# A change to a kernel

A Trainium2 kernel in Tile. Each change is traced through the code before it is run; then its result is given, and at the end why.

## The inputs

From the reference program:

~~~python
D_MODEL = 1024
BATCH = 1
SEQ = 128
DEPTH = 2
DEC_BATCH = 1
DEC_SEQ = 256
PAST_LEN = 128
GRID_W = 64
NA_HEADS = 8
NA_DH = 64
NA_ROWS = 8
NA_COLS = 16
NA_QCOL_BLOCK = 16
NA_KCOL_BLOCK = 32
DIFF_HEADS = 4
DIFF_DH = 64
RET_HEADS = 8
RET_DH = 64
RET_CHUNK = 128
LRU_WIDTH = 512
LRU_BLOCKS = 8
LRU_CONV = 4
LRU_C = 8.0
N_BRANCH = 4
BRANCH_W = 512
D_FF = 4 * D_MODEL
ROPE_BASE = 10000.0
QUERY_BLOCK = 128
EPS = 1e-6
NEG_INF = -1e30
NA_W = NA_HEADS * NA_DH
DIFF_QK_W = 2 * DIFF_HEADS * DIFF_DH
DIFF_V_W = DIFF_HEADS * 2 * DIFF_DH
RET_W = RET_HEADS * RET_DH
IN_WIDTHS = (NA_W, NA_W, NA_W, DIFF_QK_W, DIFF_QK_W, DIFF_V_W, RET_W, RET_W, RET_W, RET_W, LRU_WIDTH, LRU_WIDTH, N_BRANCH * D_MODEL)
IN_WIDTH = sum(IN_WIDTHS)
kernel_name = "hybrid_flow_backbone_ctx_prefix_step"
~~~

The reference program's inputs, by name, type and shape:

~~~text
x_prompt: float32 [1, 128, 1024]
x_sample: float32 [1, 256, 1024]
cache_na_k: float32 [1, 2, 8, 128, 64]
cache_na_v: float32 [1, 2, 8, 128, 64]
cache_diff_k: float32 [1, 2, 2, 4, 128, 64]
cache_diff_v: float32 [1, 2, 4, 128, 128]
state_ret_fwd: float32 [1, 2, 8, 64, 64]
state_ret_bwd: float32 [1, 2, 8, 64, 64]
state_lru_fwd: float32 [1, 2, 512]
state_lru_bwd: float32 [1, 2, 512]
c: float32 [1, 1024]
c_ctx: float32 [1024]
ada_w: float32 [2, 1024, 6144]
ada_b: float32 [2, 6144]
norm_mix_pre: float32 [2, 1024]
norm_mix_post: float32 [2, 1024]
norm_ffn_pre: float32 [2, 1024]
norm_ffn_post: float32 [2, 1024]
w_in: float32 [2, 1024, 10240]
na_rpb: float32 [2, 8, 15, 31]
diff_lq1: float32 [2, 64]
diff_lk1: float32 [2, 64]
diff_lq2: float32 [2, 64]
diff_lk2: float32 [2, 64]
diff_norm: float32 [2, 128]
ret_theta_fwd: float32 [2, 8]
ret_theta_bwd: float32 [2, 8]
ret_norm: float32 [2, 512]
lru_conv_w: float32 [2, 4, 512]
lru_conv_b: float32 [2, 512]
lru_wa_fwd: float32 [2, 8, 64, 64]
lru_ba_fwd: float32 [2, 512]
lru_wx_fwd: float32 [2, 8, 64, 64]
lru_bx_fwd: float32 [2, 512]
lru_lam_fwd: float32 [2, 512]
lru_wa_bwd: float32 [2, 8, 64, 64]
lru_ba_bwd: float32 [2, 512]
lru_wx_bwd: float32 [2, 8, 64, 64]
lru_bx_bwd: float32 [2, 512]
lru_lam_bwd: float32 [2, 512]
w_branch: float32 [2, 4, 512, 1024]
w_out: float32 [2, 1024, 1024]
mlp_w1: float32 [2, 1024, 4096]
mlp_w2: float32 [2, 4096, 1024]
~~~

## The kernel

This version passes the check below. Parts that the changes do not touch are left out, as marked.

~~~python
import math
from contextlib import ExitStack
import numpy as np
import concourse.bass as bass
import concourse.tile as tile
from concourse import mybir
from concourse._compat import with_exitstack
F32 = mybir.dt.float32
F32R = mybir.dt.float32r
AF = mybir.ActivationFunctionType
ALU = mybir.AluOpType
PSUM = bass.MemoryType.PSUM
DRAM = bass.MemoryType.DRAM
DEPTH = 2
D = 1024
KT = D // 128
NTOK = 384
# ... lines 18 to 21 left out
R_MIX, R_FFN, R_CB, R_CW, R_BAF, R_BXF, R_LF, R_BAB, R_BXB, R_LB, R_SF, R_SB, R_RN, R_DN, R_END = (
# ... lines 23 to 49 left out
class Clock:
    HOP = dict(PE=0.1, ACT=0.14, DVE=0.2, POOL=0.06, SP=0.0)
    def __init__(self):
        self.eng = dict(PE=0.0, ACT=0.0, DVE=0.0, POOL=0.0, SP=0.0, Q=0.0, DMA=0.0)
        self.read = {}
        self.ready, self.used, self.slots, self.by, self.free_at, self.parts = {}, {}, {}, {}, {}, {}
    def alloc(self, t, tag, bufs):
        live = self.slots.setdefault(tag, [])
# ... lines 58 to 76 left out
    def at(self, needs):
        return max((x if isinstance(x, float) else self.when(x, "") for x in needs), default=0.0)
# ... lines 79 to 82 left out
    def note(self, eng, cost, outs, ins, dma=0.0):
# ... lines 84 to 93 left out
        self.eng[eng] = e
# ... lines 95 to 114 left out
        self.clock, self.raw, self.key = clock, raw, key
# ... lines 116 to 149 left out
            return n / 600 * (aps[0].shape[0] / 128 if "tile_position" in k else 1)
# ... lines 151 to 156 left out
def run(gen):
    for _ in gen:
        pass
@with_exitstack
def hybrid_flow_kernel(ctx: ExitStack, tc: tile.TileContext, I, O):
    nc = tc.nc
    cp = ctx.enter_context(tc.tile_pool(name="cp", bufs=1))
    wp = ctx.enter_context(tc.tile_pool(name="wp", bufs=1))
    sp = ctx.enter_context(tc.tile_pool(name="sp", bufs=1))
    ps = ctx.enter_context(tc.tile_pool(name="ps", bufs=1, space=PSUM))
    dp = ctx.enter_context(tc.tile_pool(name="dp", bufs=1, space=DRAM))
    ctx.enter_context(tc.manual_schedule())
    clock = Clock()
    ACT, DVE, POOL = (Engine(clock, e, k) for e, k in ((nc.scalar, "ACT"), (nc.vector, "DVE"), (nc.gpsimd, "POOL")))
    PE, SP = Engine(clock, nc.tensor, "PE"), Engine(clock, nc.sync, "SP")
    act, dve, pool, mm = ACT.activation, DVE, POOL, PE.matmul
    BUFS = {"raw": 2, "wh": 3, "wl": 3}
    def wtile(shape, dt, tag):
        return clock.alloc(wp.tile(shape, dt, tag=tag, name=tag, bufs=BUFS[tag]), tag, BUFS[tag])
    def stile(shape, tag, bufs, dt=F32):
        return clock.alloc(sp.tile(shape, dt, tag=tag, name=tag, bufs=bufs), tag, bufs)
# ... lines 178 to 181 left out
    def half():
        return stile([128, 512], "half", 6)
    def big():
        return stile([128, 1024], "big", 4)
    def small(n, tag="small", bufs=24):
        return stile([128, n], tag, bufs)
    NB = dict(y=6, mm=2)
    def bank(tag="y"):
        return clock.alloc(ps.tile([128, 512], F32, tag=tag, name=tag, bufs=NB[tag]), tag, NB[tag])
# ... lines 191 to 199 left out
    def load_x_tile(l, t):
        x = big()
        SP.dma_start(x, x_src(l, t))
        return x
    ada0 = []
    for t, tag, n in ((wp, "raw", 2), (wp, "raw", 2), (sp, "hh", 1), (sp, "hl", 1)):
        ada0.append(clock.alloc(t.tile([128, 3072 if t is sp else 2048], F32, tag=tag, name=tag, bufs=n), tag, n))
    ada0 = [b[:, c:c + 1024] for b in ada0 for c in range(0, b.shape[1], 1024)]
    def load_ada0(h, k):
        src = I["ada_w"][0, k * 128:(k + 1) * 128, 0:2048].rearrange("p (c h x) -> p h c x", c=2, h=2)[:, h]
        if h and 4 <= k < 7:
            b = [stile([128, 512], "v", 6) for _ in range(2)]
            for c in range(2):
                SP.dma_start(b[c], src[:, c])
            return b
        if h:
            b = stile([128, 1024], "sbd", 1) if k == 7 else wtile([128, 1024], F32, "wh" if k < 2 else "wl")
        else:
            b = ada0[k]
        SP.dma_start(b.rearrange("p (c x) -> p c x", c=2), src)
        return [b[:, 0:512], b[:, 512:1024]]
    def stage_mix_row(eng, r, l):
        eng.dma_start(r[R_MIX:R_MIX + 8], I["norm_mix_pre"][l].rearrange("(r c) -> r c", c=128))
    ada0_cols = [[load_ada0(0, 0)], []]
    ACT.dma_start(rp[0:8], I["c_ctx"].rearrange("(r c) -> r c", c=128))
    ACT.dma_start(rp[8:16], I["c"].rearrange("o (r c) -> (o r) c", c=128))
    ACT.dma_start(ident, I["const"][:, C_ID:C_ID + 128])
    ada0_cols[0].extend(load_ada0(0, k) for k in range(1, 4))
    X = [load_x_tile(0, 0)]
    ada0_cols[0].extend(load_ada0(0, k) for k in range(4, KT))
    rows0 = big()
    br0, R0 = rows0[:, 0:512], rows0[:, 512:1024]
    dve.memset(rows0, 0.0)
    stage_mix_row(POOL, row0, 0)
    for c in range(2):
        src = I["ada_b"][0, c * 1024:(c + 1) * 1024].rearrange("(h u x) -> u h x", h=2, u=2)
        for q in range(2):
            r = 64 * c + q
            POOL.dma_start(br0[r:r + 33:32].rearrange("u (h x) -> u h x", h=2), src)
    def transpose(out, in_, n=128):
        PE.transpose(out, in_, ident[0:n, 0:n])
    condT = cp.tile([128, KT, 32], F32, name="condT")
    dve.memset(condT, 0.0)
    acc0, pt = bank("mm"), bank("mm")
    transpose(pt[:, 0:16], rp[0:16], 16)
    th = small(16)
    act(th, pt[:, 0:16], AF.Tanh, scale=0.5)
# ... lines 247 to 252 stand in the diff
        v = small(n)
        dve.tensor_scalar(v, ss, 1.0 / width, EPS, op0=ALU.mult, op1=ALU.add)
        r = small(n)
        pool.tensor_tensor(r, v, mhalf[:, 0:n], op=ALU.pow)
        return r
    xscr = dp.tile([NTOK, D], F32, name="xscr")
    gscr = {(l, g): dp.tile([2, D], F32, name=f"gscr{l}{g}") for l in range(DEPTH) for g in (1, 2)}
    def stage_rows(l):
        r = rowt[l] = tmp()[0:R_END, 0:128] if l else row0
        for i, (n, row, cnt) in enumerate((("norm_ffn_pre", R_FFN, 8), ("lru_conv_b", R_CB, 4),
                            ("lru_conv_w", R_CW, 16), ("lru_ba_fwd", R_BAF, 4), ("lru_bx_fwd", R_BXF, 4),
# ... lines 264 to 266 left out
            s = I[n]
            s = s[0, l] if n.startswith("state") else s[l]
# ... lines 269 to 272 left out
            (SP if l else POOL).dma_start(r[row:row + cnt], s)
            if i % 2:
                yield
        if l:
            stage_mix_row(SP, r, l)
    rowt = {0: row0}
    def turn_rows(l, p, a=0, b=R_END):
        r, pp = rowt[l], pps[l]
        transpose(p[:, 0:b], r[0:b], b)
        act(pp[:, a:b], p[:, a:b], AF.Copy)
        e = min(b, 16)
        dve.tensor_scalar(pp[:, a:e], pp[:, a:e], math.sqrt(D), None, op0=ALU.mult)
    def stage_params():
# ... lines 286 to 289 left out
        for d, n in enumerate(("ret_theta_fwd", "ret_theta_bwd")):
            s = I[n]
            yield
            SP.dma_start(thv[:, :, d], bass.AP(tensor=s.tensor, offset=s.offset, ap=[[0, 128], [8, 2], [1, 8]]))
        dl = half().rearrange("p (i l c) -> p i l c", i=4, l=2)
        for i, n in enumerate(("diff_lq1", "diff_lk1", "diff_lq2", "diff_lk2")):
            s = I[n]
# ... lines 297 to 335 left out
        for c in (-0.25, 1.0 / 3.0, -0.5, 1.0):
            dve.tensor_mul(po, po, y)
            dve.tensor_scalar(po, po, c, None, op0=ALU.add)
# ... lines 339 to 341 left out
        lp = cp.tile([128, 48], F32, name="lp")
# ... lines 343 to 348 left out
        for l in range(DEPTH):
            for c in range(2):
                dve.tensor_mul(junk, dl[:, 2 * c, l], dl[:, 2 * c + 1, l])
                dve.tensor_reduce(e2[:, 2 * l + c:2 * l + c + 1], junk, mybir.AxisListType.X, ALU.add)
        pool.tensor_tensor(e2, ec[:, 0:4], e2, op=ALU.pow)
        yield (e2,)
        for l in range(DEPTH):
            pp = pps[l]
            li = 0.8 - 0.6 * math.exp(-0.3 * l)
            nlam = cp.tile([128, 1], F32, name=f"nlam{l}")
            dve.tensor_sub(nlam, e2[:, 2 * l + 1:2 * l + 2], e2[:, 2 * l:2 * l + 1])
            dve.tensor_scalar(nlam, nlam, -li, None, op0=ALU.add)
            hb = cp.tile([128, 24], F32, name=f"hb{l}")
            dve.tensor_scalar(hb, pp[:, R_BAF:R_BAF + 24], 0.5, None, op0=ALU.mult)
            dn = cp.tile([128, 1], F32, name=f"dn{l}")
            dve.tensor_scalar(dn, pp[:, R_DN:R_DN + 1], 1.0 - li, None, op0=ALU.mult)
            rn = cp.tile([128, 4], F32, name=f"rn{l}")
            dve.tensor_scalar(rn, pp[:, R_RN:R_RN + 4], 0.5, None, op0=ALU.mult)
            lg = lp[:, 16 * l:16 * l + 16].rearrange("p (d h) -> p d h", d=2)
            lgc = cp.tile([128, 2, 4], F32, name=f"lgc{l}")
            dve.tensor_copy(lgc[0:64], lg[0:64, :, 0::2])
            dve.tensor_copy(lgc[64:128], lg[64:128, :, 1::2])
            nlb = cp.tile([128, 8], F32, name=f"nlb{l}")
            dve.tensor_scalar(nlb, lg[:, 1], -1.0, None, op0=ALU.mult)
            zt = cp.tile([128, 8, 2], F32, name=f"zt{l}")
            for d, col in enumerate((C_ZF, C_ZB)):
                dve.tensor_scalar(zt[:, :, d], lg[:, d], cst[:, col:col + 1], None, op0=ALU.mult)
            act(zt, zt, AF.Exp)
            LP[l].update(nlam=nlam, hb=hb, dn=dn, rn=rn, lg=lg, nlb=nlb, lgc=lgc, zt=zt,
                         kl=lp[:, 32 + 8 * l:40 + 8 * l].rearrange("p (d j) -> p d j", d=2))
            yield
    loads = []
# ... lines 381 to 390 stand in the diff
            ld["pieces"].append(dict(load=ld, sl=sl, dims=dims, fn=fn, pre=pre, op=None, whole=False, home=None, late=False))
        loads.append(ld)
    def issue_loads(n):
        while state["load"] < min(n, len(loads)):
            i = state["load"]
            if i >= BUFS["raw"] and loads[i - BUFS["raw"]]["left"]:
                break
            ld = loads[i]
            raw = wtile([128, 2048], F32, "raw")
            ld["raw"] = ld["view"](raw)
            SP.dma_start(ld["raw"], ld["src"])
            state["load"] += 1
    def split(hi, lo, s, idle=None):
        t, n = clock.eng, _size(s)
        if t["DVE"] + n / 1920 + n / 960 < t["ACT"] + n / 1200:
# ... lines 406 to 408 left out
        r = clock.at((hi,))
        if idle is not None and max(t["POOL"], r) + 0.1 + n / 470 + idle < max(t["DVE"], r) + 0.07 + n / 960:
            pool.tensor_tensor(lo, s, hi, op=ALU.subtract)
        else:
            dve.tensor_sub(lo, s, hi)
# ... lines 414 to 417 left out
    def home_bia():
        b = [stile([128, 640], "bia", 4, F32R)[:, 0:512] for _ in range(4)]
        return b[0:2], b[2:4]
    def home_sbd():
        return [[b[:, 0:512], b[:, 512:1024]] for b in (stile([128, 1024], "sbd", 1, F32R), stile([128, 1024], "big", 4, F32R))]
    def home_256(tags):
        def home():
            return [[stile([128, 392], t, n, F32R)[:, 0:256] for _ in range(4)] for t, n in tags]
        return home
    HOMES = [None, home_256((("setA_q", 4), ("setA_k", 4))), home_256((("setB_x", 4), ("setB_g", 4))),
             home_256((("acc", 8), ("acc", 8)))]
    def mark_first(pieces):
        for i, pc in enumerate(pieces):
            pc["home"], pc["late"] = HOMES[i], i > 0
    def ahead(i):
# ... lines 433 to 439 stand in the diff
            p = stream[state["split"]]
            ld = p["load"]
            if ld["raw"] is None:
                issue_loads(state["load"] + 1)
                if ld["raw"] is None:
                    break
            if p["sl"] is not None:
                s = p["sl"](ld["raw"])
                if p["home"]:
                    hi, lo = p["home"]()
                    for n in range(len(hi)):
                        split(hi[n], lo[n], half_of(s, n))
                else:
                    hi = p["dims"](wtile([128, 1024], F32R, "wh"))
                    lo = p["dims"](wtile([128, 1024], F32R, "wl"))
                    split(hi, lo, s, POOL_WHOLE)
                p["op"] = (hi, lo)
                ld["left"] -= 1
            state["split"] += 1
        issue_loads(len(loads))
    def prepare_steps(i, n, when):
        for j in range(i, n):
            pc = stream[j]
            ld = pc["load"]
            if state["split"] < j:
                yield lambda: None if state["split"] < j else 0.0
            issue_loads(len(loads))
            if not pc["home"]:
                yield lambda: None if not when() or state["split"] < j else clock.at((ld["raw"],))
                prepare(j)
                continue
            yield (ld["raw"],)
            hi, lo = pc["home"]()
            for n in range(len(hi)):
                split(hi[n], lo[n], half_of(pc["sl"](ld["raw"]), n), POOL_SMALL)
                yield (ld["raw"],)
            pc["op"] = (hi, lo)
            ld["left"] -= 1
            state["split"] += 1
    def later(gen, tag, cap=(0, 0)):
        task = dict(gen=gen, tag=tag, cap=cap, need=())
        if cap == (0, 0):
            active.append(task)
        else:
            queue.append(task)
    def advance(task):
        r = next(task["gen"], "end")
        if r == "end":
            active.remove(task)
        else:
            task["need"] = r or ()
# ... lines 491 to 507 stand in the diff
            if max(clock.eng["DVE"], clock.eng["ACT"]) > now + BACKLOG or clock.free("y", 6, 2) > now or state["held"] > 4:
                return
            need = task["need"]
            if need() if callable(need) else clock.at(need) <= now:
                advance(task)
    def drain_side(tag):
        while any(t["tag"] == tag for t in queue + active):
            admit()
            for task in list(active):
                if not callable(task["need"]) or task["need"]():
                    advance(task)
    def run_stream():
        stream.extend(p for ld in loads for p in ld["pieces"])
        whole_loads.extend(p for p in stream if p["sl"] is None)
        i = 0
        while i < len(stream):
            p = stream[i]
            if i:
                prepare(ahead(i))
            if p["pre"]:
                p["pre"]()
            poll()
            n = 1
# ... lines 531 to 538 stand in the diff
            for j in range(i, i + n):
                stream[j]["op"] = None
            i += n
    def greedy(gens, rush=()):
        rush = dict(rush)
        def at(g, need):
            t = need() if callable(need) else clock.at(need)
            return math.inf if t is None else max(t - rush.get(g, 0.0), now)
        todo = [[g, next(g)] for g in gens]
        while todo:
            now = min(clock.eng["ACT"], clock.eng["DVE"])
            c = min(todo, key=lambda c: at(*c))
            r = next(c[0], "end")
            if r == "end":
# ... lines 553 to 555 left out
    def tail_products(f, ops, done):
        for t in range(3):
# ... lines 558 to 560 left out
            for s, n in order:
                f(s, t, n, *ops[s])
                yield (clock.eng["PE"],)
                if s == 3:
                    done.append((t, n))
    def products(i, order, rd, f):
        for s, h in order:
            def need():
                if len(rd) <= h or stream[i + s]["op"] is None:
                    return None
                hi, lo = stream[i + s]["op"]
                return max(rd[h], clock.eng["PE"], clock.at((lo[-1] if isinstance(lo, list) else lo,)))
            yield need
            f(s, *stream[i + s]["op"])
    def hl_tiles():
        t = (stile([128, KT, NTOK], "hh", 1, F32R), stile([128, KT, NTOK], "hl", 1, F32R))
        clock.parts.update((x.name, KT) for x in t)
# ... lines 578 to 580 left out
    def square(v, s):
        if v.space == PSUM or clock.eng["ACT"] < clock.eng["DVE"]:
            act(stile([128, 512], "vctx", 1), v, AF.Square, accum_out=s)
# ... lines 584 to 590 left out
    def post_norm(x, t, y, G, done):
# ... lines 592 to 602 left out
        dve.tensor_mul(d[1], y[1], G[q][1])
        yield (r,)
        for n in range(2):
            xs = halves(x)[n]
            dve.scalar_tensor_tensor(xs, d[n], r, xs, op0=ALU.mult, op1=ALU.add)
    def pre_norm_a(x, tag, out, banks=None):
# ... lines 609 to 615 left out
        xn = [half() for _ in range(2)]
        dve.tensor_scalar(xn[0], x[:, 0:512], r, None, op0=ALU.mult)
        act(xn[1], x[:, 512:1024], AF.Copy, scale=r)
        for n in range(2):
            yield (xn[n],)
            out.append(banks[n] if banks else bank(tag))
            for j in range(4):
                transpose(out[n][:, j * 128:(j + 1) * 128], xn[n][:, j * 128:(j + 1) * 128])
    def pre_norm_b(t, H, AB, ps_, rd):
        q = min(t, 1)
        hh, hl = H
        dst = slice(t * 128, (t + 1) * 128)
        for n in range(2):
            p = ps_[n]
            yield lambda n=n, p=p: clock.at((p, AB[n][0])) if n < len(AB) else None
            A, B = AB[n]
            hf = half()
            on_act = clock.eng["ACT"] < clock.eng["DVE"]
            for j in range(4):
                k = n * 4 + j
                s = slice(j * 128, (j + 1) * 128)
                if on_act:
                    act(hf[:, s], p[:, s], AF.Identity, scale=A[:, k, q:q + 1], bias=B[:, k, q:q + 1])
                else:
                    dve.tensor_scalar(hf[:, s], p[:, s], A[:, k, q:q + 1], B[:, k, q:q + 1], op0=ALU.mult, op1=ALU.add)
            hv = hf.rearrange("p (j c) -> p j c", j=4)
            yield (hf,)
            split(hh[:, n * 4:n * 4 + 4, dst], hl[:, n * 4:n * 4 + 4, dst], hv)
            rd.append(clock.at((hl,)))
    def pre_norm(x, t, H, AB, tag, rd):
# ... lines 646 to 705 stand in the diff
    def gain_tiles(l, g):
        G = []
        for q in range(2):
            G.append([stile([128, 512], "v", 6) for _ in range(2)])
            for n in range(2):
                s = gscr[l, g][q:q + 1, n * 512:(n + 1) * 512]
                SP.dma_start(G[q][n], s.to_broadcast([128, 512]))
        return G
    def triple(p, pairs):
        n = len(pairs)
        for i, (ah, al, bh, bl) in enumerate(pairs):
# ... lines 717 to 721 left out
    def add_proj_cm(l, c0, n, H, evac, pre=None):
        def piece(i):
            def fn(hi, lo):
                p = bank("mm")[:, 0:NTOK]
                hh, hl = H()
                yield from triple(p, [(hi[:, k], lo[:, k], hh[:, k], hl[:, k]) for k in range(KT)])
                evac(i, p)
            return fn
        for i in range(0, n, 2):
            src = I["w_in"][l][:, c0 + i * 128:c0 + i * 128 + 256].rearrange("(k p) c -> p k c", p=128)
            add_load(src, lambda raw: raw.rearrange("p (k c) -> p k c", k=KT),
                     [((lambda v, s=s: v[:, :, s * 128:(s + 1) * 128]),
                       (lambda t: t.rearrange("p (k c) -> p k c", k=KT)),
                       piece(i + s), pre if i + s == 0 else None) for s in range(2)])
    def add_proj_tm(l, c0, H, evac, first=False):
        st = {}
        def part(i, t, hi, lo):
            hh, hl = H()
            if i == 0:
                st[t] = bank()
                state["held"] += 1
            tk = slice(t * 128, (t + 1) * 128)
            p = st[t][:, (i % 2) * 256:(i % 2) * 256 + 256] if first else st[t]
            n, k0 = (4, (i // 2) * 4) if first else (2, i * 2)
            for kk in range(n):
                k = k0 + kk
                wh, wl = half_of(hi, kk), half_of(lo, kk)
                mm(p, hh[:, k, tk], wh, start=i + kk == 0, stop=False)
# ... lines 750 to 754 left out
        def piece(kq):
            def fn(hi, lo):
                for t in range(3):
                    part(kq, t, hi, lo)
                    yield
            return fn
        for khalf in range(2):
            src = I["w_in"][l][khalf * 512:(khalf + 1) * 512, c0:c0 + 512].rearrange("(k p) c -> p k c", p=128)
# ... lines 763 to 773 left out
    def add_layer(l):
        S = {}
        P = lambda k: LP[l][k]
# ... lines 777 to 861 left out
        def diff_head(h):
            pr, rb = h // 2, 64 * (h % 2)
# ... lines 864 to 867 left out
            at = big()
            atv = at[:, 0:768].rearrange("p (b t c) -> p b t c", b=3, t=2)
            def combine(er):
                (e0, s0), (e1, s1) = er
                yield (s0, s1)
                r0, r1 = inverse(s0), inverse(s1)
# ... lines 874 to 948 left out
            return stile([128, 392], "acc", 8)
# ... lines 950 to 958 left out
            dve.tensor_scalar(xd[:, 0:NL], xp[:, 0:NL], cw(0), P("pp")[:, R_CB + j:R_CB + j + 1], op0=ALU.mult, op1=ALU.add)
# ... lines 960 to 990 left out
        def lru_tile(j):
# ... lines 992 to 1028 left out
            for d in range(2):
# ... lines 1030 to 1032 left out
                st = P("pp")[:, (R_SF, R_SB)[d] + j:(R_SF, R_SB)[d] + j + 1]
# ... lines 1034 to 1057 left out
        def rg_evac(j, p):
# ... lines 1059 to 1064 left out
            if j == 0:
                S["sbd"] = stile([128, 1024], "sbd", 1)
                pool.memset(S["sbd"], 0.0)
                sbd = S["sbd"].rearrange("p (d j c) -> p d j c", d=2, j=4)
# ... lines 1069 to 1085 left out
        def ret_pair(j):
# ... lines 1087 to 1128 left out
            sbd = S["sbd"].rearrange("p (d j c) -> p d j c", d=2, j=4)
# ... lines 1130 to 1196 left out
        def na_pair(j):
# ... lines 1198 to 1255 left out
            p = bank()
# ... lines 1257 to 1261 left out
            o = bank()[:, 0:384]
            vs = [S["nv"][1], S["nv"][2], vc]
            hsl = [slice((2 * j + hh) * 64, (2 * j + hh) * 64 + 64) for hh in range(2)]
            for hh in range(2):
                mm(o[64 * hh:64 * hh + 64, 0:128], S["nv"][0][:, hsl[hh]], pts[hh][:, 768:896],
                   start=True, stop=True, tile_position=(0, 64 * hh))
            for b in range(3):
                for hh in range(2):
                    mm(o[64 * hh:64 * hh + 64, 128:384], vs[b][:, hsl[hh]], ptv[hh][:, b].rearrange("p t c -> p (t c)"),
                       start=b == 0, stop=b == 2, tile_position=(0, 64 * hh))
# ... lines 1272 to 1275 left out
        acc, th = {}, {}
        def gate_evac(i, p):
            t = stile([128, NTOK], "th", 4)
            act(t, p, AF.Tanh, scale=0.5)
            th[i] = t
        def split_m(d):
            mh, ml = S["M"]
            act(mh[:, d], acc[d], AF.Copy, scale=0.5)
            dve.scalar_tensor_tensor(ml[:, d], acc[d], 0.5, mh[:, d], op0=ALU.mult, op1=ALU.subtract)
        def add_gate_branch(bi, ykey, first, last):
            Y = {}
            def split_y(j):
                yh, yl = stile([128, NTOK], "yh", 4, F32R), stile([128, NTOK], "yl", 4, F32R)
                split(yh, yl, S[ykey][j])
                Y["h"].append(yh)
                Y["l"].append(yl)
            def split_task():
                Y["h"], Y["l"] = [], []
                yield lambda: S["yfree"]
                S["yfree"] = False
                for j in range(4):
                    yield lambda: S[ykey][j] is not None
                    split_y(j)
# ... lines 1299 to 1308 stand in the diff
                        d = 2 * dd + s
                        p = bank("mm")[:, 0:NTOK]
                        c = slice(s * 128, (s + 1) * 128)
                        yield from triple(p, [(hi[:, k, c], lo[:, k, c], Y["h"][k], Y["l"][k]) for k in range(4)])
                        if first:
                            acc[d] = atile()[:, 0:NTOK]
                            dve.scalar_tensor_tensor(acc[d], th[d], 1.0, p, op0=ALU.add, op1=ALU.mult)
                        else:
                            t = th[d]
                            dve.scalar_tensor_tensor(t, t, 1.0, p, op0=ALU.add, op1=ALU.mult)
                            (dve if last else pool).tensor_tensor(acc[d], acc[d], t, op=ALU.add)
                    if dd == 3:
                        S["yfree"] = True
                    if last and dd == 2:
                        S["M"] = hl_tiles()
                    if last and dd >= 2:
                        for d in range(4) if dd == 2 else range(4, 8):
                            split_m(d)
                return fn
            for dq in range(2):
                add_proj_cm(l, 6144 + bi * 1024 + dq * 512, 4, H, lambda i, p, dq=dq: gate_evac(dq * 4 + i, p))
                src = I["w_branch"][l, bi][:, dq * 512:(dq + 1) * 512].rearrange("(k p) c -> p k c", p=128)
                add_load(src, lambda raw: raw.rearrange("p (k c) -> p k c", k=4),
                         [((lambda v, s=s: v[:, :, s * 256:(s + 1) * 256]),
                           (lambda t: t.rearrange("p (k c) -> p k c", k=4)),
                           piece(dq * 2 + s), need_y if dq + s == 0 else None) for s in range(2)])
            S["split_" + ykey] = split_task
        def out_mm(k, t, hi, lo, banks=(0, 1)):
            mh, ml = S["M"]
            tk = slice(t * 128, (t + 1) * 128)
            for n in banks:
                p, wh, wl = S["y"][t][n], half_of(hi, n), half_of(lo, n)
                mm(p, mh[:, k, tk], wh, start=k == 0, stop=False)
                mm(p, ml[:, k, tk], wh, start=False, stop=False)
                mm(p, mh[:, k, tk], wl, start=False, stop=k == KT - 1)
        def add_out():
            def piece(k):
                def fn(hi, lo):
                    if k == 0:
                        S["y"] = [[bank() for _ in range(2)] for _ in range(3)]
                    for t in range(3):
                        out_mm(k, t, hi, lo)
                        yield
                return fn
            for k in range(0, KT, 2):
                src = I["w_out"][l][k * 128:(k + 2) * 128].rearrange("(k p) c -> p k c", p=128)
# ... lines 1355 to 1360 left out
        def out_tail(i):
            prepare(i + 4)
            ops = [stream[i + s]["op"] for s in range(4)]
            done = []
            S["H2"] = S["M"]
            rd = [[], [], []]
            def rows_(t):
                yield from post_norm(S["X"][t], t, S["y"][t], S["G"], done)
                yield from pre_norm(S["X"][t], t, S["H2"], (S["A2"], S["B2"]), "y", rd[t])
            def ups(t):
                hh, hl = S["H2"]
                tk = slice(t * 128, (t + 1) * 128)
                p = []
                def part(s, hi, lo):
                    if not p:
                        p.append(bank("mm"))
                    c = slice((s // 2) * 256, (s // 2) * 256 + 256)
                    for kk in range(4):
                        k = (s % 2) * 4 + kk
                        wh, wl = half_of(hi, kk), half_of(lo, kk)
                        mm(p[0][:, c], hh[:, k, tk], wh, start=s + kk == 0, stop=False)
                        mm(p[0][:, c], hl[:, k, tk], wh, start=False, stop=False)
                        mm(p[0][:, c], hh[:, k, tk], wl, start=False, stop=s == 3 and kk == 3)
                yield from products(i + 4, ((0, 0), (2, 0), (1, 1), (3, 1)), rd[t], part)
                p = p[0]
                yield (p,)
                r = half()
# ... lines 1388 to 1393 left out
            def turn(t, r, tag):
                yield (r,)
                p = bank(tag)
# ... lines 1397 to 1399 left out
                if t < 2:
                    sh, sl = (stile([128, 640], "bia", 4, F32R)[:, 0:512] for _ in range(2))
                else:
                    b = stile([128, 1024], "sbd", 1, F32R)
                    sh, sl = b[:, 0:512], b[:, 512:1024]
                act(sh, p, AF.Copy)
                dve.tensor_sub(sl, p, sh)
                for f in range(4):
                    s_[f, t] = (sh[:, f * 128:(f + 1) * 128], sl[:, f * 128:(f + 1) * 128])
            tail = tail_products(lambda s, t, n, hi, lo: out_mm(KT - 4 + s, t, hi, lo, (n,)), ops, done)
# ... lines 1410 to 1416 stand in the diff
        def up_mm(p, tk, hi, lo):
            hh, hl = S["H2"]
            yield from triple(p[:, tk], [(hi[:, k], lo[:, k], hh[:, k, tk], hl[:, k, tk]) for k in range(KT)])
        def up_evac(f, p):
            p = p[:, 0:NTOK]
            r = tmp()[:, 0:NTOK]
            act(r, p, AF.Relu)
            dve.tensor_mul(r, r, p)
            sh = stile([128, NTOK], "yh", 4, F32R)
            sl = stile([128, NTOK], "yl", 4, F32R)
            act(sh, r, AF.Copy)
            dve.tensor_sub(sl, r, sh)
            for t in range(3):
                s_[f, t] = (sh[:, t * 128:(t + 1) * 128], sl[:, t * 128:(t + 1) * 128])
        def down_mm(f, t, hi, lo, banks=(0, 1)):
            sh, sl = s_[f, t]
            for n in banks:
                p, wh, wl = S["z"][t][n], half_of(hi, n), half_of(lo, n)
                mm(p, sh, wh, start=f == 0, stop=False)
                mm(p, sl, wh, start=False, stop=False)
                mm(p, sh, wl, start=False, stop=f == 31)
        def add_mlp():
            def up(f):
                def fn(hi, lo):
                    p = bank("mm")
                    yield from up_mm(p, slice(0, NTOK), hi, lo)
                    up_evac(f, p)
                return fn
            def down(f):
                def fn(hi, lo):
                    for t in range(3):
                        down_mm(f, t, hi, lo)
                        yield
                return fn
            def w1(f):
                src = I["mlp_w1"][l][:, f * 128:f * 128 + 256].rearrange("(k p) c -> p k c", p=128)
                add_load(src, lambda raw: raw.rearrange("p (k c) -> p k c", k=KT),
                         [((lambda v, s=s: v[:, :, s * 128:(s + 1) * 128]),
                           (lambda t: t.rearrange("p (k c) -> p k c", k=KT)), up(f + s), None) for s in range(2)])
            def w2(f, pre=None):
                src = I["mlp_w2"][l][f * 128:f * 128 + 256].rearrange("(k p) c -> p k c", p=128)
                add_load(src, lambda raw: raw.rearrange("p (k c) -> p k c", k=2),
                         [((lambda v, s=s: v[:, s]), (lambda t: t), down(f + s), None if s else pre) for s in range(2)])
            n = len(loads)
            for f in (0, 2):
                w1(f)
            mark_first(loads[n]["pieces"] + loads[n + 1]["pieces"])
            for ld in loads[n:]:
                for s, pc in enumerate(ld["pieces"]):
                    pc["sl"] = lambda v, s=s: v[:, 4 * s:4 * s + 4]
                    pc["dims"] = lambda t: t.rearrange("p (k c) -> p k c", k=4)
            w1(4)
            w2(0, lambda: drain_side("turn"))
            w2(2)
            for f in range(6, 30, 2):
                w1(f)
                w2(f - 2)
            w1(30)
            for f in (28, 30):
                w2(f)
            tail = loads[-2]["pieces"][0]
# ... lines 1478 to 1483 stand in the diff
            tail = tail_products(lambda s, t, n, hi, lo: down_mm(28 + s, t, hi, lo, (n,)), ops, done)
            nxt = layers[l + 1] if l + 1 < DEPTH else None
            if nxt is None:
                def out(t):
                    yield from post_norm(S["X"][t], t, S["z"][t], S["G2"], done)
                    dst = O["y_p"][0] if t == 0 else O["y_s"][0, (t - 1) * 128:t * 128]
                    SP.dma_start(dst, S["X"][t])
                greedy([tail] + [out(t) for t in range(3)])
                return 4
            H = nxt["S"]["H"] = hl_tiles()
            nxt["S"]["hst"] = stile([128, 8], "hst", 2)
            A, B = mix_cols(l + 1)
            rd = [[], [], []]
            def rows_(t):
                yield from post_norm(S["X"][t], t, S["z"][t], S["G2"], done)
                SP.dma_start(xscr[t * 128:(t + 1) * 128], S["X"][t])
# ... lines 1500 to 1514 left out
        add_gate_branch(1, "yB", True, False)
        add_proj_cm(l, col(6), 4, H, rq_evac)
        add_proj_cm(l, col(7), 4, H, rk_evac)
        add_gate_branch(3, "yD", False, False)
        add_proj_tm(l, col(2), H, v_evac("nv", O["na_v"][0, l], 8))
        add_proj_cm(l, col(0), 4, H, nq_evac)
        add_proj_cm(l, col(1), 4, H, nk_evac)
        add_gate_branch(2, "yC", False, False)
        add_gate_branch(0, "yA", False, True)
        add_out()
# ... lines 1525 to 1563 stand in the diff
    S0["hst"] = stile([128, 8], "hst", 2)
    def mod_product(h, k):
        hs = slice(h * 256, (h + 1) * 256)
        for c in range(2):
            for u in range(2):
                g = 32 * (2 * c + u)
                mm(acc0[g:g + 32, hs], condT[:, k], ada0_cols[h][k][c][:, u * 256:(u + 1) * 256],
                   start=k == 0, stop=k == KT - 1, tile_position=(0, g))
    def modulation(h, k0):
        hs = slice(h * 256, (h + 1) * 256)
        for k in range(k0, KT):
            t = clock.at(ada0_cols[h][k])
            yield lambda: 0.0 if clock.eng["PE"] > t else t
            mod_product(h, k)
        yield (clock.at((acc0,)),)
        dve.tensor_add(R0[:, hs], acc0[:, hs], br0[:, hs])
        yield (clock.at((R0,)),)
        for j in range(2):
            js = slice((2 * h + j) * 128, (2 * h + j + 1) * 128)
            transpose(pt[:, js], R0[:, js])
        yield (clock.at((pt,)),)
        pv = pt[:, hs].rearrange("p (j c u q) -> p c u j q", j=2, c=2, u=2)
        for c in range(2):
            dve.tensor_copy(mod0[:, 2 * c + h].rearrange("p (u j) q -> p u j q", u=2), pv[:, c, :, :, 0:2])
        for q in range(2):
            dve.scalar_tensor_tensor(A0[:, 4 * h:4 * h + 4, q], mod0[:, 2 + h, :, q], 1.0,
                                     pps[0][:, R_MIX + 4 * h:R_MIX + 4 * h + 4], op0=ALU.add, op1=ALU.mult)
        if h == 0:
            S0["H"] = hl_tiles()
        AB.append((A0, mod0[:, 0:2].rearrange("p g j q -> p (g j) q")))
    def start(i):
        for k in range(4):
            mod_product(0, k)
        turn_rows(0, pt, 0, 8)
        issue_loads(1)
        X.extend([load_x_tile(0, 1)])
        ada0_cols[1].extend(load_ada0(1, k) for k in range(2))
        X.extend([load_x_tile(0, 2)])
        ada0_cols[1].extend(load_ada0(1, k) for k in range(2, KT))
        issue_loads(2)
        SP.dma_start(cst, I["const"][:, 0:C_END])
        rd, turned = [[], [], []], [[], [], []]
        first = layers[0]["first"]
        banks = [bank() for _ in range(6)]
        def rows_(t):
            yield from pre_norm_a(X[t], None, turned[t], banks[t::3])
            yield lambda: 0.0 if AB else None
            yield from pre_norm_b(t, S0["H"], AB, turned[t], rd[t])
        def down(t):
            yield lambda: 0.0 if AB else None
            yield from first(i, t, rd[t])
        def rest():
            yield lambda: 0.0 if all(len(b) == 2 for b in turned) else None
            run(stage_rows(0))
        greedy([modulation(0, 4), modulation(1, 0), rows_(0), down(0), prepare_steps(i, i + 4, lambda: True), rows_(1), down(1),
                rows_(2), down(2), rest(), prepare_steps(i + 4, i + 6, lambda: len(rd[2]) == 2)])
        turn_rows(0, pt, 8)
        later(stage_params(), "yB")
        return 4
# ... lines 1623 to 1625 left out
    drain_side("out")
# ... lines 1627 to 1652 left out
~~~

## The check

Each version is built for the chip and then run in the instruction-level simulator with its race detector on. The run must end, and the outputs must be finite and agree with the reference within bounds. A version can fail by a data race, a semaphore race, a deadlock, NaN or inf, wrong values, a read of memory that it has not written, or a refusal by the build. The simulator fills memory that was never written with NaN and refuses most reads of bytes that still belong to an earlier tile. Tile gives a tile its slot at its first write; tiles of one tag take their slots in the order in which the code first writes them, while other ready work may be reordered; a deadlock over slots is found when the kernel is built. The race detector takes semaphore waits and drains, with what follows from them, as order. Queue order serves between TensorE's matmuls and transposes, except in the row-tile case below; on another engine it does not order a compute instruction's write after an earlier compute instruction's read, whatever the distance. It also counts as data races, when nothing orders them, two engines on one PSUM bank and 32-partition quadrant, reads included; two matmuls from different row tiles of one tiling mode into one bank and quadrant; and two Pool instructions in which different Q7 cores both read or both write the same 16 partitions, the cores being counted from each operand's start partition. A wait on an engine's compute instruction covers its earlier compute instructions. Most reads of SBUF or PSUM bytes last written under another tensor's name are refused, padding included.

## Change 1, to the kernel above

~~~diff
--- before.py
+++ after.py
@@ -247,6 +247,8 @@
     dve.tensor_scalar(th, th, 0.5, 0.5, op0=ALU.mult, op1=ALU.add)
     dve.tensor_mul(condT[:, :, 0:2].rearrange("p k q -> p q k"),
                    th.rearrange("p (q k) -> p q k", q=2), pt[:, 0:16].rearrange("p (q k) -> p q k", q=2))
+    ones = cp.tile([128, 32], F32, name="ones")
+    pool.memset(ones, 1.0)
     mhalf = cp.tile([128, 8], F32, name="mhalf")
     pool.memset(mhalf, -0.5)
     def rstd_(ss, n, width):
@@ -381,10 +383,11 @@
     state = dict(load=0, split=0, held=0)
     LA = 2
     queue, active, stream, whole_loads = [], [], [], []
-    LIMIT = (8, 4)
+    LIMIT = (8, 2)
     POOL_SMALL, POOL_WHOLE = 0.5, 1.75
     RUSH = (0.3, 0.0, 0.0)
     BACKLOG = 2.25
+    WHOLE_AHEAD = 0.25
     def add_load(src, view, pieces):
         ld = dict(src=src, view=view, pieces=[], raw=None, left=len(pieces))
         for sl, dims, fn, pre in pieces:
@@ -433,7 +436,7 @@
         n = LA
         while i + 1 < len(stream) and not stream[i + 1]["late"] and (n or stream[i + 1]["home"]):
             i += 1
-            n -= stream[i]["home"] is None
+            n -= stream[i]["home"] is None and stream[i]["sl"] is not None
         return i
     def prepare(i):
         while state["split"] <= min(i, len(stream) - 1):
@@ -491,17 +494,20 @@
     def admit():
         while queue and all(sum(t["cap"][i] for t in active) + queue[0]["cap"][i] <= LIMIT[i] for i in range(2)):
             active.append(queue.pop(0))
-    def unsplit(p):
-        run(p["fn"](p["load"]["raw"]))
-        p["load"]["left"] -= 1
-        whole_loads.pop(0)
-        issue_loads(len(loads))
+    def unsplit():
+        p = whole_loads[0]
+        if p["op"] is None:
+            p["op"] = p["fn"](p["load"]["raw"])
+        if next(p["op"], "end") == "end":
+            p["load"]["left"] -= 1
+            whole_loads.pop(0)
+            issue_loads(len(loads))
     def poll():
         while whole_loads:
             raw = whole_loads[0]["load"]["raw"]
-            if raw is None or clock.at((raw,)) > clock.eng["PE"]:
+            if raw is None or max(clock.at((raw,)), clock.eng["DVE"]) > clock.eng["PE"] + WHOLE_AHEAD:
                 break
-            unsplit(whole_loads[0])
+            unsplit()
         admit()
         for task in list(active):
             now = clock.eng["PE"]
@@ -531,8 +537,8 @@
             if p["whole"]:
                 n = p["fn"](i)
             elif p["sl"] is None:
-                if whole_loads and whole_loads[0] is p:
-                    unsplit(p)
+                while whole_loads and whole_loads[0] is p:
+                    unsplit()
             else:
                 for _ in p["fn"](*p["op"]):
                     poll()
@@ -646,60 +652,64 @@
         out = []
         yield from pre_norm_a(x, tag, out)
         yield from pre_norm_b(t, H, (AB, AB), out, rd)
-    def add_ada(l, g, done):
+    def add_ada(l, part, tags):
+        g = {2: 1, 5: 2}.get(part)
         st = {}
-        def start():
+        def finish():
+            acc = st["acc"]
             br, pr = half(), half() if g else None
             dve.memset(br, 0.0)
             if g:
                 dve.memset(pr, 1.0)
             for q in range(2):
-                POOL.dma_start(br[q::32], I["ada_b"][l, g * 2048:(g + 1) * 2048].rearrange("(g c) -> g c", g=4))
+                POOL.dma_start(br[32 * q::64], I["ada_b"][l, part * 1024:part * 1024 + 1024].rearrange("(u c) -> u c", u=2))
                 if g:
-                    gain = I["norm_mix_post" if g == 1 else "norm_ffn_post"][l].rearrange("(g c) -> g c", g=2)
-                    r0 = 0 if g == 1 else 64
-                    POOL.dma_start(pr[r0 + q:r0 + q + 33:32], gain)
-            st["br"], st["pr"] = br, pr
-        def piece(k):
+                    gain = I["norm_mix_post" if g == 1 else "norm_ffn_post"][l].rearrange("(u c) -> u c", u=2)
+                    POOL.dma_start(pr[32 * q::64], gain)
+            yield (*acc, br)
+            p = bank()
+            for u in range(2):
+                for q in range(2):
+                    r = 64 * u + 32 * q
+                    mm(p[r:r + 32], ones, acc[q][:, u * 512:(u + 1) * 512], start=True, stop=True, tile_position=(0, r))
+            R = half()
+            dve.tensor_add(R, p, br)
+            if g:
+                dve.scalar_tensor_tensor(R, R, math.sqrt(D), pr, op0=ALU.mult, op1=ALU.mult)
+                for q in range(2):
+                    SP.dma_start(gscr[l, g][q].rearrange("(u c) -> u c", u=2), R[32 * q::64])
+                if g == 2:
+                    layers[l]["S"]["G2"] = gain_tiles(l, 2)
+                return
+            yield (R,)
+            p = bank()
+            for j in range(4):
+                transpose(p[:, j * 128:(j + 1) * 128], R[:, j * 128:(j + 1) * 128])
+            mod = MOD[l, part] = stile([128, KT, 2], "mod", 6)
+            for u in range(2):
+                dve.tensor_copy(mod[:, 4 * u:4 * u + 4], p.rearrange("p (j g) -> p j g", j=4)[:, :, 64 * u:64 * u + 33:32])
+        def piece(i):
             def fn(raw):
-                yield
-                if k == 0:
-                    state["held"] += 1
-                    st["acc"] = bank()
-                if k == KT - 3:
-                    start()
-                for c in range(4):
-                    mm(st["acc"][32 * c:32 * c + 32], condT[:, k], raw[:, c * 512:(c + 1) * 512],
-                       start=k == 0, stop=k == KT - 1, tile_position=(0, 32 * c))
-                if k == KT - 1:
-                    R = half()
-                    dve.tensor_add(R, st["acc"], st["br"])
-                    state["held"] -= 1
-                    if g:
-                        gr = slice(0, 64) if g == 1 else slice(64, 128)
-                        dve.scalar_tensor_tensor(R[gr], R[gr], math.sqrt(D), st["pr"][gr], op0=ALU.mult, op1=ALU.mult)
-                    def finish():
-                        yield (R,)
-                        p = bank()
-                        for j in range(4):
-                            transpose(p[:, j * 128:(j + 1) * 128], R[:, j * 128:(j + 1) * 128])
-                        mod = stile([128, 4, 4, 2], "mod", 4)
-                        pv = p.rearrange("p (j g q) -> p g j q", j=4, g=4)
-                        for c in range(4):
-                            dve.tensor_copy(mod[:, c], pv[:, c, :, 0:2])
-                        if g:
-                            for q in range(2):
-                                r0 = gr.start + q
-                                SP.dma_start(gscr[l, g][q].rearrange("(n c) -> n c", n=2), R[r0:r0 + 33:32])
-                        done(mod)
+                if i == 0:
+                    drain_side("ada")
+                    st["acc"] = [stile([128, 1024], *t) for t in tags]
+                for kk in range(2):
+                    k = 2 * i + kk
+                    for q in range(2):
+                        acc, c = st["acc"][q], condT[:, k, q:q + 1]
+                        if k == 0:
+                            dve.tensor_scalar(acc, raw[:, kk], c, None, op0=ALU.mult)
+                        else:
+                            dve.scalar_tensor_tensor(acc, raw[:, kk], c, acc, op0=ALU.mult, op1=ALU.add)
+                        yield
+                if i == 3:
                     later(finish(), "ada")
             return fn
-        for k in range(KT):
-            src = I["ada_w"][l, k * 128:(k + 1) * 128, g * 2048:(g + 1) * 2048]
-            add_load(src, lambda raw: raw, [(None, None, piece(k), None)])
-    def scale_cols(mod, c0, pp, row):
+        for i in range(KT // 2):
+            src = I["ada_w"][l, i * 256:(i + 1) * 256, part * 1024:(part + 1) * 1024].rearrange("(k p) c -> p k c", p=128)
+            add_load(src, lambda raw: raw.rearrange("p (k c) -> p k c", k=2), [(None, None, piece(i), None)])
+    def scale_cols(sc, pp, row):
         A = stile([128, KT, 2], "A", 2)
-        sc = mod[:, c0:c0 + 2].rearrange("p g j q -> p (g j) q")
         for q in range(2):
             dve.scalar_tensor_tensor(A[:, :, q], sc[:, :, q], 1.0, pp[:, row:row + 8], op0=ALU.add, op1=ALU.mult)
         return A
@@ -1299,10 +1309,10 @@
             def need_y():
                 drain_side(ykey)
                 if last:
+                    drain_side("ada")
                     S["X"] = [load_x_tile(l, t) for t in range(3)]
                     S["G"] = gain_tiles(l, 1)
-                    S["A2"] = scale_cols(G[(l, 2)], 0, pps[l], R_FFN)
-                    S["B2"] = G[(l, 1)][:, 2:4].rearrange("p g j q -> p (g j) q")
+                    S["A2"], S["B2"] = scale_cols(MOD[l, 4], pps[l], R_FFN), MOD[l, 3]
             def piece(dd):
                 def fn(hi, lo):
                     for s in range(2):
@@ -1410,7 +1420,6 @@
             r = [rows_(t) for t in range(3)]
             greedy([tail, r[0], ups(0), prepare_steps(i + 5, i + 8, None), r[1], ups(1), r[2], ups(2),
                     prepare_steps(i + 8, i + 10, lambda: len(rd[2]) == 2)], zip(r, RUSH))
-            S["G2"] = gain_tiles(l, 2)
             S["z"] = [[bank() for _ in range(2)] for _ in range(3)]
             return 8
         s_ = {}
@@ -1478,6 +1487,7 @@
             tail["home"], loads[-2]["pieces"][1]["home"] = home_bia, home_sbd
             tail["whole"], tail["fn"] = True, mlp_tail
         def mlp_tail(i):
+            drain_side("ada")
             prepare(i + 4)
             ops = [stream[i + s]["op"] for s in range(4) if i + s < len(stream)]
             done = []
@@ -1525,39 +1535,36 @@
         n_mixer = len(loads)
         add_mlp()
         return dict(S=S, first=first, n_mixer=n_mixer)
-    G = {}
+    MOD = {}
     layers = []
     pps = [cp.tile([128, R_END], F32, name=f"pp{l}") for l in range(DEPTH)]
     LP = [dict(pp=pp) for pp in pps]
     def mix_cols(l):
-        mod = G[(l, 0)]
-        return scale_cols(mod, 2, pps[l], R_MIX), mod[:, 0:2].rearrange("p g j q -> p (g j) q")
-    def ada(l, g):
-        def done(mod):
-            G[(l, g)] = mod
-        return add_ada(l, g, done)
+        return scale_cols(MOD[l, 1], pps[l], R_MIX), MOD[l, 0]
     def take(f, *a):
         n = len(loads)
         r = f(*a)
         out = loads[n:]
         del loads[n:]
         return r, out
+    def spread(body, ad, lo, hi):
+        n = len(ad)
+        out = []
+        for i, ld in enumerate(body):
+            out.append(ld)
+            while i >= lo and ad and (n - len(ad)) * (hi - lo) <= (i - lo) * n:
+                out.append(ad.pop(0))
+        assert not ad
+        return out
+    BIG2, BIG_SBD = (("big", 4), ("big", 4)), (("big", 4), ("sbd", 1))
     for l in range(DEPTH):
-        ad = []
-        for ll, g in ((l, 1), (l, 2), (l + 1, 0)):
-            if ll < DEPTH:
-                ad += take(ada, ll, g)[1]
+        ad = [ld for part in (2, 3, 4) for ld in take(add_ada, l, part, BIG2)[1]]
+        ad2 = [ld for ll, part in ((l, 5), (l + 1, 0), (l + 1, 1)) if ll < DEPTH for ld in take(add_ada, ll, part, BIG_SBD)[1]]
         lay, body = take(add_layer, l)
-        lay["n_mixer"] -= len(loads)
+        n = lay["n_mixer"] - len(loads)
         layers.append(lay)
-        lo, hi = 2, lay["n_mixer"] - 6
-        n = len(ad)
-        for i, ld in enumerate(body):
-            loads.append(ld)
-            while i >= lo and ad and (n - len(ad)) * (hi - lo) <= (i - lo) * n:
-                loads.append(ad.pop(0))
-        assert not ad
-    mod0 = G[(0, 0)] = stile([128, 4, 4, 2], "mod", 4)
+        loads.extend(spread(body[:n], ad, 2, n - 8) + spread(body[n:], ad2, 7, len(body) - n - 6))
+    mod0 = stile([128, 4, 4, 2], "mod0", 1)
     A0 = stile([128, KT, 2], "A", 2)
     AB = []
     S0 = layers[0]["S"]
~~~

### Trace

1. The hunks, in order:
 - `ones` [128,32] F32 in `cp`, filled by a Pool memset.
 - `LIMIT` goes from (8,4) to (8,2); `WHOLE_AHEAD` is new.
 - `ahead`: whole pieces (`sl` None) no longer count against `LA`.
 - `unsplit`/`poll`: whole pieces become generators advanced one `next` at a time.
 - `run_stream`: loops `unsplit()` until the piece is gone.
 - `add_ada`: one 1024-wide part, accumulated on DVE in two [128,1024] tiles (tags `big`/`sbd`); `finish` uses two `bank()` calls (tag `y`), and `mod` is [128,8,2] with 6 slots.
 - `need_y`: drains "ada", reads `MOD`.
 - `out_tail`: `S["G2"]` moves into `finish`.
 - `mlp_tail`: drains "ada" first.
 - Driver: `spread` puts parts 2, 3, 4 in the mixer, and part 5 with the next layer's 0 and 1 inside the MLP body; `mod0` gets its own tag.

2. `ones`. It is written once by Pool under its own name, then read as stationary operand [128,32] against `acc[q][:, u*512:(u+1)*512]`. The output `p[r:r+32]`, r = 64u+32q, takes 0, 64, 32, 96, matching `tile_position=(0, r)`. The contraction is 128 rows and N=512 fp32 is exactly one bank. The four products share one bank but lie in four quadrants, and `start=True` clears only the written quadrants (the Trainium skill, PSUM). They are column tiles, not row tiles. This closes.

3. Do the values agree with the old grouping? `acc[q]` sums `raw[:, kk] * condT[:, k, q]` for k = 2i+kk: i=0 gives k 0, 1; i=3 gives 6, 7. The k=0 `tensor_scalar` initialises, so no stale bytes enter. The ones product sums over partitions. `br[32*q::64]` names rows 0, 64 for q=0 and 32, 96 for q=1, with source [2,512]. After the transposes, `64*u:64*u+33:32` picks columns 64u and 64u+32, the two q, for `mod[:, 4*u:4*u+4]` of shape [128,4,2]. Old group 1 columns 2:4 were part 3 (`B2`), and group 2 columns 0:2 were part 4 (`A2`). Parts 2 and 5 are the gains. The values agree.

4. DVE operands: `acc`, `raw` and the pointer scalar all start at partition 0 in SBUF, all F32. Legal, and no two-quadrant input pair arises.

5. Generators and the `raw` slots. A piece yields four times and the fifth `next` returns "end"; only then does `left` fall to 0. `issue_loads` refuses load i while `loads[i-2]["left"]` is nonzero, so a third raw tile is not written while reads of the first remain to be emitted. With the new `ahead`, `prepare` may break on a missing raw, but it is called again at each i, when every earlier piece has run. This closes.

6. Mixer placement. `add_out` contributes 4 loads and the last branch 6, so the piece with the last `need_y` is in load n-8. `spread(body[:n], ad, 2, n - 8)` pops its last of 12 no later than about load 2 + 11(n-10)/12, rounded up, which is before n-8. `drain_side("ada")` in `need_y` then empties the tasks before three `big` tiles for `S["X"]`. The accumulators take two of four `big` slots. Whether side tasks fit the other two rests on caps in left-out lines; `LIMIT` was lowered to 2, and nothing printed contradicts it.

7. `big` and `sbd` in the MLP. `S["X"]` holds 3 `big`, the accumulator 1: total 4. The `sbd` tile made by `turn` is read by `down_mm` for f = 0..3, in MLP loads 3 and 4. MLP order is w1(0), w1(2), w1(4), w2(0), w2(2), w1(6), w2(4), w1(8), and so on; the first `ad2` load comes after index 7. Its raw needs load 6 fully split, which with `LA` = 2 is reached only around load 5. The `sbd` reads are emitted by then. This closes.

8. PSUM in the MLP. Who holds the `y` banks while `ad2` runs? `NB = dict(y=6, mm=2)`, and `bank()` defaults to "y". `out_tail` ends with `S["z"] = [[bank() for _ in range(2)] for _ in range(3)]`: six `y` tiles. `down_mm` writes them with `start=f == 0` and `stop=f == 31`. All six get slots at f=0, in load 3. They are last read by `post_norm(S["X"][t], t, S["z"][t], ...)` inside `mlp_tail`. So from load 3 to the tail, 6 of 6 `y` slots are held.

9. Does `finish` need a `y` bank in that window? Layer 0: `ad2` has 12 loads (parts 5, 0, 1 with 4 each), lo=7. The MLP body has 16 w1 and 16 w2 loads = 32, so hi = 26. Pops fall where 19·c <= 12·(i-7): c=0 at i=7, c=1 at 9, c=2 at 11, c=3 at 12, c=4 at 14. Part 5's fourth piece, after load 12, calls `later(finish(), "ada")`. `finish` runs `p = bank()` and then `mm(p[r:r+32], ones, ...)`: a seventh live `y` tile.

10. Can the side scheduler postpone it until z is free? `poll` returns when `clock.free("y", 6, 2) > now`, so it may hold the task back. But part 0's first piece (after load 14) runs `drain_side("ada")`, which ignores that test and advances every task whose `need` is not callable. The `need` of `finish` is a tuple, so the products are emitted there. If that were somehow passed, `mlp_tail` itself begins with `drain_side("ada")`, still before `tail` and `post_norm`.

11. What does the new product wait for? Its first write needs one z tile released, and release needs the z reads in `post_norm`. Those need the accumulation up to f=31. At load 14 most of those matmuls are still to come, and they are emitted after the waiting product on the same TensorE stream under `manual_schedule()`. Could they be moved ahead? Even then, `mod` feeds layer 1, but part 5 makes `G2`: `finish` writes `gscr` from `R`, `gain_tiles` reads it, and `post_norm` multiplies `y[1]` by `G[q][1]` with `G2` before finishing. `R` comes from the blocked `p`. So the z reads wait for `G2`, `G2` for `p`, and `p` for a z slot: a cycle through data as well as queue order.

12. Did the old code have this cycle? Its ada loads ended at `n_mixer - 6`, with one held `y` bank counted in `state["held"]`, and none lay in the MLP. The new spread into `body[n:]` created the demand. The `mm` tag does not help, as `finish` never asks for it.

13. Remaining places. `v`: `G` and `G2` hold 4 each of 6, and `G` is finished after `out_tail`; fine. `mod`: at most parts 3, 4 and then 0, 1 live, under 6. Layer 1 has `ad2` of 4 loads, and its `finish` meets the same six z banks.

14. Weighing. The arithmetic, shapes and DRAM hand-over close. The one fault is certain on every schedule: a seventh `y` bank requested while six z accumulators cannot be released without it. The slot cycle should be found when the kernel is built, as a deadlock.

Verdict before the run: it deadlocks (chance of passing: 3 in 100).

### Result

The version deadlocked.

~~~text
DeadlockException: Deadlock detected!
Tile y_6830 (needed by I-6831, InstMatmult from kernel.py::119) is waiting for a slot of tag 'y' (without tag= or offset=, a tile's tag is its name) of pool 'ps' (bufs=6); all of that tag's slots are held by y_6018, y_6019, y_6020, y_6021, y_6022, y_6023.
If the tiles on a line above must be live at the same time, raise bufs= for their tag or give some of them another tag.
  line 1656, in kernel: with tile.TileContext(nc) as tc:
~~~

## Trying a fix

Steps 8 to 11 found it: y_6830 is the product tile of `finish`, y_6018 to y_6023 are the six z tiles. MLP parts need `mm` banks, and a drain before `home_sbd`, split ahead of `w1(30)`, reuses the last accumulators' slots.

~~~diff
--- before.py
+++ after.py
@@ -655,4 +655,5 @@
     def add_ada(l, part, tags):
         g = {2: 1, 5: 2}.get(part)
+        where = "y" if part in (2, 3, 4) else "mm"
         st = {}
         def finish():
@@ -668,5 +669,5 @@
                     POOL.dma_start(pr[32 * q::64], gain)
             yield (*acc, br)
-            p = bank()
+            p = bank(where)
             for u in range(2):
                 for q in range(2):
@@ -683,5 +684,5 @@
                 return
             yield (R,)
-            p = bank()
+            p = bank(where)
             for j in range(4):
                 transpose(p[:, j * 128:(j + 1) * 128], R[:, j * 128:(j + 1) * 128])
@@ -1480,5 +1481,5 @@
             for f in range(6, 30, 2):
                 w1(f)
-                w2(f - 2)
+                w2(f - 2, (lambda: drain_side("ada")) if f == 28 else None)
             w1(30)
             for f in (28, 30):
~~~

An up piece holds one of two `mm` banks and `finish` the other, each product being read before the next is asked for. The last `ad2` load follows MLP index 25 at the latest; the drain at index 28 precedes the split into `home_sbd`, so both accumulators are read first. Parts 2, 3 and 4 keep `y`. The risk is in left-out side tasks that a drain inside `poll` may advance. Chance of passing: 77 in 100.

The patched version passed the check.

The run confirms that with `mm` banks for parts 5, 0 and 1 the build gets past the deadlock and the check passes; the patched version was not run on a chip. It cures the fault and keeps the change. It is `home_sbd` that reuses the last accumulators' slots, not the drain. The pass does not show that the drain at `f == 28` is needed; it fixes when pending `finish` work is emitted.

## Why change 1 failed

Tag `y` has six slots (`NB = dict(y=6, mm=2)`), and a seventh tile must wait for a release. Here that release comes only after `post_norm` reads z, and `post_norm` needs `G2`, which part 5's `finish` makes from the tile that waits. Before the change no ada load lay among the MLP loads. The MLP's own `mm` tiles are released after `up_evac`, so that tag keeps turning over.

On a chip. The build stops while the instructions are being ordered, so no program exists and nothing reaches a chip.

The trace in hindsight. Steps 8 to 11 decided it, and their counts hold on recounting: 16 + 16 = 32 MLP loads, hi = 26, 12 `ad2` loads in layer 0 and 4 in layer 1, insertions at 7, 9, 11, 12 and 14. Step 6 left the mixer's side-task space to left-out caps; the pass of the patched version settles that the mixer parts fit with `y` banks. That pass also supports the closures on `ones`, row mapping, `v` and `mod`, whose lines the patch leaves alone. For `big` and `sbd` it supports the patched version with its added drain; step 7 did not look at `home_sbd`, which takes both tags near the end of the MLP, so its "This closes" went further than its reading. Which variables stand behind the tile names stays an inference.

To carry over. When side work that takes a PSUM bank is moved into another phase, count the slots of its tag held throughout that phase, and check whether the holders' last read depends on that side work's own result, or on instructions queued behind it on the same engine. With every slot of the tag held, either is enough for a deadlock, the second where `manual_schedule()` fixes that engine's order. A scheduler test that postpones the work does not help where a forced drain bypasses it.
